# A change to a kernel

A Trainium2 kernel in Tile. Each change is traced through the code before it is run; then its result is given, and at the end why.

## The inputs

From the reference program:

~~~python
D_MODEL = 1024
BATCH = 1
SEQ = 1024
DEPTH = 1
CONV_WIDTH = D_MODEL // 2
RWKV_WIDTH = D_MODEL - CONV_WIDTH
RWKV_HEAD = 64
RWKV_HEADS = RWKV_WIDTH // RWKV_HEAD
CONV_K = 31
DECAY_LORA = 64
A_LORA = 64
GATE_LORA = 160
D_FF = 2816
FFN_CONV_K = 3
N_RWKV_IN = 3 * RWKV_WIDTH + DECAY_LORA + A_LORA + GATE_LORA
N_IN = 2 * CONV_WIDTH + N_RWKV_IN
RWKV_SPLITS = (RWKV_WIDTH, 2 * RWKV_WIDTH, 3 * RWKV_WIDTH,
               3 * RWKV_WIDTH + DECAY_LORA, 3 * RWKV_WIDTH + DECAY_LORA + A_LORA)
RMS_EPS = 1e-6
LN_EPS = 1e-5
LNX_EPS = 64e-5
kernel_name = 'hymba_conformer_rwkv7_convffn_adaln'
_drawn_inputs = setup_inputs
def setup_inputs(seed: int = 0) -> dict:
    key = jax.random.key(seed)
    ks = jax.random.split(key, 32)
    L = DEPTH
    nrm = lambda k, shape, s: jax.random.normal(k, shape, jnp.float32) * s
    return {
        'x': nrm(ks[0], (BATCH, SEQ, D_MODEL), 1.0),
        'c': nrm(ks[1], (BATCH, D_MODEL), 1.0),
        'ada_w': nrm(ks[2], (L, D_MODEL, 6 * D_MODEL), 0.5 * D_MODEL ** -0.5),
        'ada_b': nrm(ks[3], (L, 6 * D_MODEL), 0.02),
        'mix_pre_g': 1.0 + nrm(ks[4], (L, D_MODEL), 0.05),
        'mix_post_g': 1.0 + nrm(ks[5], (L, D_MODEL), 0.05),
        'w_in': nrm(ks[6], (L, D_MODEL, N_IN), D_MODEL ** -0.5),
        'conv_dw_w': nrm(ks[7], (L, CONV_K, CONV_WIDTH), CONV_K ** -0.5),
        'conv_dw_b': nrm(ks[8], (L, CONV_WIDTH), 0.02),
        'conv_ln_g': 1.0 + nrm(ks[9], (L, CONV_WIDTH), 0.05),
        'conv_ln_b': nrm(ks[10], (L, CONV_WIDTH), 0.02),
        'rwkv_mu': jax.random.uniform(ks[11], (L, N_RWKV_IN), jnp.float32),
        'w0': jax.random.uniform(ks[12], (L, RWKV_WIDTH), jnp.float32, minval=-5.0, maxval=1.0),
        'w2': nrm(ks[13], (L, DECAY_LORA, RWKV_WIDTH), 0.5 * DECAY_LORA ** -0.5),
        'a0': nrm(ks[14], (L, RWKV_WIDTH), 0.5),
        'a2': nrm(ks[15], (L, A_LORA, RWKV_WIDTH), 0.5 * A_LORA ** -0.5),
        'g2': nrm(ks[16], (L, GATE_LORA, RWKV_WIDTH), GATE_LORA ** -0.5),
        'k_k': 0.85 + nrm(ks[17], (L, RWKV_WIDTH), 0.05),
        'k_a': 1.0 + nrm(ks[18], (L, RWKV_WIDTH), 0.05),
        'r_k': nrm(ks[19], (L, RWKV_HEADS, RWKV_HEAD), 0.1),
        'lnx_g': 1.0 + nrm(ks[20], (L, RWKV_WIDTH), 0.05),
        'lnx_b': nrm(ks[21], (L, RWKV_WIDTH), 0.02),
        'w_out': nrm(ks[22], (L, D_MODEL, D_MODEL), D_MODEL ** -0.5),
        'ffn_pre_g': 1.0 + nrm(ks[23], (L, D_MODEL), 0.05),
        'ffn_post_g': 1.0 + nrm(ks[24], (L, D_MODEL), 0.05),
        'w_up': nrm(ks[25], (L, D_MODEL, 2 * D_FF), D_MODEL ** -0.5),
        'ffn_dw_w': nrm(ks[26], (L, FFN_CONV_K, 2 * D_FF), FFN_CONV_K ** -0.5),
        'ffn_dw_b': nrm(ks[27], (L, 2 * D_FF), 0.02),
        'w_down': nrm(ks[28], (L, D_FF, D_MODEL), D_FF ** -0.5),
    }
def setup_inputs(seed=0):
    import zlib
    import numpy as np
    out = dict(_drawn_inputs(seed))
    spreads = {}
    factors = {'mix_pre_g': 2.736,
     'mix_post_g': 3.394,
     'conv_dw_b': 7.297,
     'conv_ln_g': 15.844,
     'conv_ln_b': 38.348,
     'w2': 4.748,
     'k_k': 34.796,
     'k_a': 4.057,
     'lnx_g': 19.837,
     'lnx_b': 52.64,
     'ffn_pre_g': 2.963,
     'ffn_post_g': 4.189,
     'ffn_dw_b': 7.504}
    for name, (base, spread) in spreads.items():
        noise = np.random.default_rng([zlib.crc32(name.encode()), seed]).standard_normal(out[name].shape)
        drawn = base * np.exp(spread * noise) if base else spread * noise
        out[name] = __import__('jax').numpy.asarray(drawn.astype(out[name].dtype))
    for name, factor in factors.items():
        out[name] = (out[name] * factor).astype(out[name].dtype)
    return out
~~~

## The kernel

This version passes the check below.

~~~python
import math
import numpy as np
import concourse.bass as bass
import concourse.tile as tile
from concourse import mybir
F32 = mybir.dt.float32
F32R = mybir.dt.float32r
I32 = mybir.dt.int32
AF = mybir.ActivationFunctionType
ALU = mybir.AluOpType
PSUM = bass.MemoryType.PSUM
DRAM = bass.MemoryType.DRAM
P = 128
D = 1024
T = 1024
HT = 512
NK = D // P
QK = 4
NT = 2
CH = 2
ET = 128
CW = 512
NQ = 7
NFF = 2816
NU = NFF // P
NM = 2 * NU
KC = 31
DEC = math.exp(-0.5)
C38 = math.sqrt(3 / 8)
_cols = {}
_n = 0
for _name, _k in (("c", 8), ("ada_b", 48), ("mix_pre_g", 8), ("mix_post_g", 8),
                  ("ffn_pre_g", 8), ("ffn_post_g", 8), ("conv_w", 4 * KC), ("conv_b", 4),
                  ("ln_g", 4), ("ln_b", 4), ("mu", 15), ("w0", 4), ("a0", 4), ("k_k", 4),
                  ("k_a", 4), ("r_k", 4), ("lnx_g", 4), ("lnx_b", 4), ("ffn_w", 3 * NM),
                  ("ffn_b", NM)):
    _cols[_name] = _n
    _n += _k
NPV = _n
_cc = {}
_m = 0
for _name, _k in (("ident", 128), ("bones", 128), ("cblk", 128), ("nmean", 1), ("m_mq", 65),
                  ("m_off", 64), ("ones", 1), ("hind", 2)):
    _cc[_name] = _m
    _m += _k
NCC = _m
def constants():
    t = np.zeros((P, NCC), np.float32)
    i = np.arange(P)
    t[:, _cc["ident"]:_cc["ident"] + 128] = np.eye(P)
    blk = (i[:, None] // 64 == i[None, :] // 64).astype(np.float32)
    t[:, _cc["bones"]:_cc["bones"] + 128] = blk
    t[:, _cc["cblk"]:_cc["cblk"] + 128] = np.eye(P) - blk / 64
    t[:, _cc["nmean"]] = -1.0 / CW
    s, u = i[:, None] % 64, np.arange(64)[None, :]
    t[:, _cc["m_mq"] + 1:_cc["m_mq"] + 65] = u >= s
    t[:, _cc["m_off"]:_cc["m_off"] + 64] = u // 16 > s // 16
    t[:, _cc["ones"]] = 1
    t[:64, _cc["hind"]] = 1
    t[64:, _cc["hind"] + 1] = 1
    return t
def build(nc, tc, I, O):
    V, S, G = nc.vector, nc.scalar, nc.gpsimd
    cp = tc.alloc_tile_pool(name="const", bufs=1)
    wp = tc.alloc_tile_pool(name="w", bufs=3)
    dr = tc.alloc_tile_pool(name="dr", bufs=1, space=DRAM)
    hp = tc.alloc_tile_pool(name="hp", bufs=8)
    x0p = tc.alloc_tile_pool(name="x0p", bufs=1)
    def slot(pool, tag, name, n=HT, bufs=1, dt=F32):
        return pool.tile([P, n], dt, name=f"{tag}_{name}", tag=tag, bufs=bufs)
    x0 = [slot(x0p, "x", f"0_{k}", bufs=8) for k in range(NK)]
    pv = cp.tile([P, NPV], F32, name="pv")
    cst = cp.tile([P, NCC], F32, name="cst")
    w2a2 = cp.tile([P, 512], F32, name="w2a2")
    first = lambda: tc.high_priority(offset=1000000)
    with first():
        for k in range(NK):
            nc.sync.dma_start(x0[k], I["xT"][0, k])
            if k == 1:
                nc.sync.dma_start(pv, I["pv"])
            if k == 5:
                nc.sync.dma_start(cst, I["cst"])
    def col(name, j=0, n=1):
        o = _cols[name] + j
        return pv[:, o:o + n]
    def cc(name, n):
        return cst[:, _cc[name]:_cc[name] + n]
    ident, bones, cblk = (cc(n, 128) for n in ("ident", "bones", "cblk"))
    nmean = cc("nmean", 1).broadcast_to([P, P])
    m_a, m_mq, m_off = cc("m_mq", 64), cc("m_mq", 65)[:, 1:], cc("m_off", 64)
    ones, hind = cc("ones", 1), cc("hind", 2)
    EPS_RMS, EPS_LN, EPS_LNX = 1e-6, 1e-5, 64e-5
    small = cp.tile([P, 5], F32, name="small")
    oka, ZERO = small[:, 0:4], small[:, 4:5]
    V.memset(ZERO, 0.0)
    om = cp.tile([P, 15], F32, name="om")
    V.tensor_scalar(om, col("mu", 0, 15), -1.0, 1.0, ALU.mult, ALU.add)
    V.tensor_scalar(oka, col("k_a", 0, 4), -0.5, 1.0, ALU.mult, ALU.add)
    mod = cp.tile([P, 48], F32, name="mod")
    sc = cp.tile([P, 8], F32, name="sc")
    V.tensor_scalar(sc, col("c", 0, 8), 0.5, None, ALU.mult)
    th = mod[:, 0:8]
    S.activation(th, sc, AF.Tanh, bias=ZERO)
    V.scalar_tensor_tensor(sc, th, 1.0, sc, ALU.add, ALU.mult)
    for name, j, n in (("w0", 0, 4), ("a0", 0, 4), ("k_a", 0, 4), ("conv_w", 0, 4 * KC),
                       ("ln_g", 0, 4), ("ln_b", 0, 4), ("ffn_w", 0, 3 * NU), ("ffn_b", 0, NU)):
        V.tensor_scalar(col(name, j, n), col(name, j, n), 0.5, None, ALU.mult)
    carry_q = cp.tile([P, 15], F32, name="carry_q")
    carry_z = cp.tile([P, NM, 2], F32, name="carry_z")
    ps_pool = tc.alloc_tile_pool(name="ps", bufs=1, space=PSUM)
    def bank(name, tag="s", bufs={"m": 2, "s": 2, "w": 2, "c": 1, "y": 1}):
        return ps_pool.tile([P, 512], F32, name=name, tag=tag, bufs=bufs[tag])
    def weight(src, name, n=512, pool=wp, bufs=3, e=G):
        w = slot(pool, "w", name, n, bufs)
        nc.sync.dma_start(w, src)
        hi = slot(pool, "wh", name, n, bufs, F32R)
        S.copy(hi, w)
        lo = slot(pool, "wl", name, n, bufs, F32R)
        e.tensor_tensor(lo, w, hi.bitcast(F32), ALU.subtract)
        return hi, lo
    spare = iter(())
    clock = [0.0]
    threads = []
    class Counted:
        def matmul(self, out, w, x, start, stop):
            cols, half = x.free_size(), w.partition_size() <= 64
            clock[0] += (cols if x.dtype == F32R else 4 * cols) / 2400 / (2 if half else 1)
            return nc.tensor.matmul(out, w, x, start=start, stop=stop)
        def transpose(self, out, in_, identity):
            clock[0] += 0.1
            return nc.tensor.transpose(out=out, in_=in_, identity=identity)
    TE = Counted()
    def spawn(g):
        threads.append([clock[0], g])
    def tick():
        for t in list(threads):
            if t[0] <= clock[0]:
                with first():
                    d = next(t[1], None)
                if d is None:
                    threads.remove(t)
                else:
                    t[0] = clock[0] + d
    def run(g):
        while True:
            try:
                next(g)
            except StopIteration as e:
                return e.value
    def mix(g):
        while True:
            try:
                wake = clock[0] + next(g)
            except StopIteration as e:
                return e.value
            tick()
            while clock[0] < wake:
                clock[0] = max(clock[0], min([wake] + [t[0] for t in threads]))
                tick()
    def project(ps, src, x, name, n=P, k0=0, k1=None, *args):
        K = len(x)
        for k0 in range(k0, k1 or K, 4):
            kn = min(4, K - k0)
            wh, wl = weight(src[:, k0 * n:(k0 + kn) * n], f"{name}_{k0}", kn * n, *args)
            next(spare, None)
            for k in range(k0, k0 + kn):
                o = slice((k - k0) * n, (k - k0 + 1) * n)
                xh, xl = x[k]
                TE.matmul(ps, wh[:, o], xh, start=k == 0, stop=False)
                TE.matmul(ps, wh[:, o], xl, start=False, stop=False)
                TE.matmul(ps, wl[:, o], xh, start=False, stop=k == K - 1)
                if (k - k0) % QK == QK - 1:
                    yield 0
    def rstd(acc, name, rhs, nh, scale, epsv, guard=None, tag="x", b="m"):
        cps = bank(f"c_{name}", b)
        for tt in range(4):
            TE.matmul(cps[:, tt * nh:(tt + 1) * nh], acc[:, tt * P:(tt + 1) * P], rhs, start=True, stop=True)
        r = cp.tile([P, 4 * nh], F32, name=f"r_{name}", tag=f"rs{tag}", bufs=2)
        x, t = (cp.tile([P, 4 * nh], F32, name=f"{z}_{name}", tag=f"{z}{tag}", bufs=1) for z in ("rx", "rt"))
        if guard is None:
            V.tensor_scalar(x, cps[:, :4 * nh], scale, epsv, ALU.mult, ALU.add)
        else:
            V.tensor_scalar(x, cps[:, :4 * nh], scale, guard * guard, ALU.mult, ALU.max)
        V.tensor_scalar(r.bitcast(I32), x.bitcast(I32), -0.5, float(0x5f3759df), ALU.mult, ALU.add)
        for _ in range(2):
            V.scalar_tensor_tensor(t, r, C38, x, ALU.mult, ALU.mult)
            V.tensor_tensor(t, t, r, ALU.mult)
            V.scalar_tensor_tensor(t, t, -10 / 3 * C38, t, ALU.add, ALU.mult)
            V.scalar_tensor_tensor(r, t, 15 / 8, r, ALU.add, ALU.mult)
        return r
    def bcast(r, name, nh, rx=None, b="m"):
        rb = bank(f"rb_{name}", b)
        if nh > 1:
            rx = rx.rearrange("p (a j) -> p a j", a=4)
            V.tensor_copy(rx.rearrange("p a (h j) -> p (a h) j", h=nh), r.unsqueeze(2).broadcast_to([P, 4 * nh, P // nh]))
        for tt in range(4):
            lt = rx[:, tt] if nh > 1 else r[:, tt:tt + 1].broadcast_to([P, P])
            TE.matmul(rb[:, tt * P:(tt + 1) * P], lt, ident, start=True, stop=True)
        return rb
    def sumsq(tiles, name, pool):
        acc = slot(pool, "xa", name)
        for k, t in enumerate(tiles):
            sq = acc if k == 0 else slot(pool, "sq", f"{name}{k}", bufs=2)
            S.activation(sq, t, AF.Square, bias=ZERO)
            if k:
                V.tensor_tensor(acc, acc, sq, ALU.add)
        return acc
    def h_slot(name, dt=F32R):
        return slot(hp, "hl", name, HT, 9, dt)
    def modulate(x, g, b, name, e=None):
        hh = slot(hp, "hh", name, HT, 8, F32R)
        S.activation(hh, x, AF.Identity, scale=g, bias=b)
        V.tensor_scalar(x, x, g, b, ALU.mult, ALU.add)
        hl = h_slot(name)
        (e or G).tensor_tensor(hl, x, hh.bitcast(F32), ALU.subtract)
        return hh, hl
    def load_h(src, name):
        x = h_slot(f"x{name}", F32)
        nc.sync.dma_start(x, src)
        return x
    with first():
        rb = bcast(rstd(sumsq(x0, "x0", x0p), "x0", ones, 1, 1.0 / D, EPS_RMS), "x0", 1)
    gm = mod[:, 8:16]
    def ada_cols(j, src, name, pool, tag, bufs, apool, atag, b="m", share=()):
        acc = slot(apool, atag, name, bufs=2 if share else 1)
        accs = [acc]
        for k in range(NK):
            w = slot(pool, tag, f"ad{name}_{k}", bufs=bufs)
            nc.sync.dma_start(w, src[k])
            if k % 8 in share:
                t = slot(apool, atag + "s", f"{name}_{k}", bufs=4)
                S.activation(t, w, AF.Identity, scale=sc[:, k:k + 1], bias=ZERO)
                if len(accs) == 1:
                    accs.append(t)
                else:
                    G.tensor_tensor(accs[1], accs[1], t, ALU.add)
            elif k == 0:
                V.tensor_scalar(acc, w, sc[:, 0:1], None, ALU.mult)
            else:
                V.scalar_tensor_tensor(acc, w, sc[:, k:k + 1], acc, ALU.mult, ALU.add)
            yield
        yield
        yield
        ps = bank(f"adr{name}", b)
        if share:
            V.tensor_tensor(acc, acc, accs[1], ALU.add)
        for m in range(4):
            TE.matmul(ps[:, m:m + 1], acc[:, m * P:(m + 1) * P], ones, start=True, stop=True)
        V.tensor_tensor(mod[:, j:j + 4], ps[:, 0:4], col("ada_b", j, 4), ALU.add)
    h = [None] * NK
    started = {}
    def start(z):
        for part in (1, 0):
            j = part * 8 + 4 * z
            for _ in ada_cols(j, I["ada1"][part, z], f"a{part}{z}", x0p, "aw", 16, x0p, "aa", share=(2, 5)):
                pass
            if part == 1:
                V.scalar_tensor_tensor(gm[:, 4 * z:4 * z + 4], mod[:, j:j + 4], 1.0, col("mix_pre_g", 4 * z, 4), ALU.add, ALU.mult)
        for k in range(4 * z, 4 * z + 4):
            i = V.tensor_tensor(x0[k], x0[k], rb, ALU.mult)
            if z:
                tc.keep_in_program_order(i)
        for k in range(4 * z, 4 * z + 4):
            h[k] = modulate(x0[k], gm[:, k:k + 1], mod[:, k:k + 1], f"0_{k}", (V, G)[k % 2])
    with first():
        start(0)
    for i, (m, tag) in enumerate(zip((8, 10, 11, 12, 13, 14), "sswwcy")):
        started[m] = bank(f"p_first{m}", tag)
        run(project(started[m], I["w_in"][m], h, f"first{m}", P, 0, 4, x0p, 6, (G, V)[i % 2]))
    nc.sync.dma_start(w2a2, I["w2a2"])
    with first():
        start(1)
    x0p.release()
    cv = tc.alloc_tile_pool(name="cv", bufs=1, side="right")
    rw = tc.alloc_tile_pool(name="rw", bufs=1, reuse_waits="tile")
    wk = tc.alloc_tile_pool(name="wk", bufs=1, reuse_waits="tile")
    tmp_pool = [rw]
    filler = [iter(())]
    def tmp(name, n=HT, dt=F32):
        return tmp_pool[0].tile([P, HT + 2], dt, name=f"q_{name}", tag="q", bufs=NQ)[:, :n]
    H0, H1 = slice(0, 64), slice(64, 128)
    HS = ((H0, 0), (H1, 1))
    mixed = [dr.tile([8, P, HT], F32, name=f"mx{half}") for half in range(2)]
    sd = [dr.tile([2, 2, 8, 64, 64], F32, name=f"sd{i}") for i in range(2)]
    def in_tile(h, m, name, n=P):
        k0 = 4 if m in started else 0
        ps = started.pop(m) if k0 else bank(f"p_{name}", "m")
        yield from project(ps[:n], I["w_in"][m] if n == P else I["w_inl"], h, name, n, k0)
        return ps
    def shifted(ps, half, j, outs, n=P):
        q = tmp(f"s{half}_{j}", HT + 1)
        if half == 0:
            G.memset(q[:n, 0:1], 0.0)
        else:
            G.tensor_copy(q[:n, 0:1], carry_q[:n, j:j + 1])
        S.activation(q[:n, 1:], ps[:n], AF.Identity, scale=col("mu", j)[:n], bias=ZERO[:n])
        w = HT // len(outs)
        for i, out in enumerate(outs):
            a, b = ps[:n, i * w:(i + 1) * w], q[:n, i * w:(i + 1) * w]
            if len(out.shape) == 3:
                a, b = (t.rearrange("p (h t) -> p h t", t=ET) for t in (a, b))
            V.scalar_tensor_tensor(out, a, om[:n, j:j + 1], b, ALU.mult, ALU.add)
        if half == 0:
            G.tensor_copy(carry_q[:n, j:j + 1], q[:n, HT:HT + 1])
        next(filler[0], None)
    ud = [[dr.tile([P, HT], F32, name=f"u{half}_{ct}") for ct in range(4)] for half in range(2)]
    def glu(h, half, ct):
        pg = yield from in_tile(h, 2 * ct + 1, f"ug{half}_{ct}")
        sg = tmp(f"sg{half}_{ct}")
        S.activation(sg, pg, AF.Tanh, scale=0.5, bias=ZERO)
        pu = yield from in_tile(h, 2 * ct, f"u{half}_{ct}")
        u = tmp(f"u{half}_{ct}")
        V.scalar_tensor_tensor(u, sg, 1.0, pu, ALU.add, ALU.mult)
        nc.sync.dma_start(ud[half][ct], u)
        next(filler[0], None)
    def conv(half, accs, taps):
        cw = lambda ct, k: col("conv_w", ct * KC + k)
        def load(ct):
            u = slot(cv, "cu3" if ct == 3 else "cu", f"{half}_{ct}", 30 + HT)
            if half == 0:
                G.memset(u[:, 0:30], 0.0)
            else:
                nc.sync.dma_start(u[:, 0:30], ud[0][ct][:, HT - 30:])
            nc.sync.dma_start(u[:, 30:], ud[half][ct])
            accs[ct] = slot(cv, "cacc", f"{half}_{ct}", bufs=4)
            return u
        def vector():
            for ct in range(3):
                u, acc = load(ct), accs[ct]
                yield V.tensor_scalar(acc, u[:, 0:HT], cw(ct, 0), col("conv_b", ct), ALU.mult, ALU.add)
                for k in range(1, KC):
                    yield V.scalar_tensor_tensor(acc, u[:, k:k + HT], cw(ct, k), acc, ALU.mult, ALU.add)
        def scalar():
            u, acc = load(3), accs[3]
            yield S.activation(acc, u[:, 0:HT], AF.Identity, scale=cw(3, 0), bias=col("conv_b", 3))
            for k in range(1, KC):
                t = slot(cv, "ctmp", f"{half}_{k}", bufs=2)
                i = S.activation(t, u[:, k:k + HT], AF.Identity, scale=cw(3, k), bias=ZERO)
                G.tensor_tensor(acc, acc, t, ALU.add)
                yield i
        v, s = vector(), scalar()
        n = 0
        while n < 3 * KC:
            for j in range(taps):
                i = next(v, None)
                if i is not None and j == 0:
                    tc.keep_in_program_order(i)
                if n % 3 == 0:
                    i = next(s, None)
                    if i is not None:
                        tc.keep_in_program_order(i)
                n += 1
            if n >= 3 * KC:
                done.add(f"v{half}")
            yield
    def conv_norm(accs, half, b="s"):
        yield from until(f"v{half}")
        s = slot(cv, "cu", f"s{half}", 30 + HT)[:, :HT]
        V.tensor_tensor(s, accs[0], accs[1], ALU.add)
        V.tensor_tensor(s, s, accs[2], ALU.add)
        V.tensor_tensor(s, s, accs[3], ALU.add)
        yield 5
        mean = bank(f"cm{half}", b)
        TE.matmul(mean, nmean, s, start=True, stop=True)
        s2 = slot(cv, "cu3", f"s2{half}", 30 + HT)[:, :HT]
        for ct in range(4):
            V.tensor_tensor(accs[ct], accs[ct], mean, ALU.add)
            sq = s2 if ct == 0 else slot(cv, "ctmp", f"sq{half}_{ct}", bufs=2)
            S.activation(sq, accs[ct], AF.Square, bias=ZERO)
            if ct:
                G.tensor_tensor(s2, s2, sq, ALU.add)
        yield 9
        rs = rstd(s2, f"cv{half}", ones, 1, 1.0 / CW, EPS_LN, tag="c", b=b)
        yield 4
        rb = bcast(rs, f"cv{half}", 1, b=b)
        for ct in range(4):
            V.tensor_tensor(accs[ct], accs[ct], rb, ALU.mult)
            t = slot(cv, "ctmp", f"th{half}_{ct}", bufs=2)
            S.activation(t, accs[ct], AF.Tanh, scale=col("ln_g", ct), bias=col("ln_b", ct))
            S.activation(accs[ct], accs[ct], AF.Identity, scale=col("ln_g", ct), bias=col("ln_b", ct))
            V.scalar_tensor_tensor(accs[ct], t, 1.0, accs[ct], ALU.add, ALU.mult)
            nc.sync.dma_start(mixed[half][ct], accs[ct])
        done.add(f"n{half}")
    def lora(h, half):
        la = rw.tile([P, HT], F32, name=f"la{half}", tag="la", bufs=1)
        shifted((yield from in_tile(h, 8, f"la{half}")), half, 12, [la])
        S.activation(la[:64], la[:64], AF.Tanh, bias=ZERO[:64])
        return la
    def split_in(x, hh, hl):
        S.copy(hh, x)
        V.tensor_tensor(hl, x, hh.bitcast(F32), ALU.subtract)
        return hh, hl
    def split3(t, x, low):
        S.copy(t, x)
        V.tensor_tensor(t[low], x[low], t[low].bitcast(F32), ALU.subtract)
    gated = [dr.tile([4, P, HT], F32, name=f"gt{half}") for half in range(2)]
    def gate_in(h, half):
        gd = tmp(f"gd{half}")
        shifted((yield from in_tile(h, 9, f"gd{half}")), half, 13, [gd])
        S.activation(gd, gd, AF.Tanh, scale=0.5, bias=ZERO)
        V.tensor_scalar(gd, gd, 0.5, 0.5, ALU.mult, ALU.add)
        gh, gl = split_in(gd, tmp(f"gh{half}", dt=F32R), tmp(f"gl{half}", dt=F32R))
        ge = tmp(f"ge{half}")[:96]
        shifted((yield from in_tile(h, 0, f"ge{half}", 96)), half, 14, [ge], 96)
        S.activation(ge, ge, AF.Tanh, scale=0.5, bias=ZERO[:96])
        V.tensor_scalar(ge, ge, 0.5, 0.5, ALU.mult, ALU.add)
        e3 = tmp(f"e3{half}", dt=F32R)[:96]
        split3(e3, ge, slice(32, 64))
        return gh, gl, e3
    def gate_out(parts, half):
        gh, gl, e3 = parts
        wh, wl = weight(I["g2a"], f"g2{half}")
        g2b = slot(wp, "w", f"g2b{half}", bufs=3)[:96]
        nc.sync.dma_start(g2b, I["g2b"])
        w3 = slot(wp, "wh", f"g23{half}", HT, 3, F32R)[:96]
        split3(w3, g2b, slice(64, 96))
        for p in range(4):
            gb = bank(f"gt{half}{p}", "m")
            o = slice(p * P, (p + 1) * P)
            TE.matmul(gb, wh[:, o], gh, start=True, stop=False)
            TE.matmul(gb, wh[:, o], gl, start=False, stop=False)
            TE.matmul(gb, wl[:, o], gh, start=False, stop=False)
            TE.matmul(gb, w3[:, o], e3, start=False, stop=True)
            t = tmp(f"gt{half}_{p}")
            S.copy(t, gb)
            nc.sync.dma_start(gated[half][p], t)
    v3 = lambda t: t.rearrange("p (c t) -> p c t", c=8)
    flat = lambda t: t.rearrange("p i t -> p (i t)")
    bmask = lambda m, r, k: m[r].unsqueeze(1).broadcast_to([m[r].shape[0], k, 64])
    def in_heads(h, half):
        kvr = [[rw.tile([P, 2, 4, ET], F32, name=f"{x}{half}{i}", tag=x, bufs=2) for x in "kvr"] for i in range(2)]
        for p in range(4):
            for x in range(3):
                shifted((yield from in_tile(h, 10 + 3 * p + x, f"{'kvr'[x]}{half}{p}")), half, (4, 8, 0)[x] + p,
                        [kvr[i][x][:, :, p] for i in range(2)])
        return kvr
    class Step:
        pass
    def prep(s, kvr, la, sa):
        n, e = s.e, s.e
        k, v, r_ = (flat(t[:, e % 2]) for t in kvr[e % 4 // 2])
        s.v = v
        pairs = [(p, slice(p * ET, (p + 1) * ET)) for p in range(4)]
        las = la[:, e % 4 * ET:(e % 4 + 1) * ET]
        ps = bank(f"w{n}")
        cs = slot(rw, "einv", f"cs{n}")
        for p, o in pairs:
            TE.matmul(ps[:, o], w2a2[0:64, p * P:(p + 1) * P], las[0:64], start=True, stop=True)
        for p, o in pairs:
            S.activation(cs[:, o], ps[:, o], AF.Tanh, scale=0.5, bias=col("w0", p))
        ps = bank(f"a{n}")
        a_ = slot(rw, "a", n)
        for p, o in pairs:
            TE.matmul(ps[:, o], w2a2[64:128, p * P:(p + 1) * P], las[64:128], start=True, stop=True)
        sq = slot(rw, "t", f"ksq{n}", bufs=NT)
        for p, o in pairs:
            S.activation(sq[:, o], k[:, o], AF.Square, scale=col("k_k", p), bias=ZERO)
        for p, o in pairs:
            S.activation(a_[:, o], ps[:, o], AF.Tanh, scale=0.5, bias=col("a0", p))
        for c in range(8):
            V.tensor_tensor_scan(v3(cs)[:, c], ones.broadcast_to([P, 64]), v3(cs)[:, c], 0.0, ALU.add, ALU.add)
        ep = rw.tile([P, 8, 65], F32, name=f"ep{n}", tag="ep", bufs=1)
        G.memset(ep[:, :, 0:1], 1.0)
        S.activation(ep[:, :, 1:65], v3(cs), AF.Exp, scale=-DEC / 2, bias=ZERO)
        einv = cs
        S.activation(einv, cs, AF.Exp, scale=DEC / 2, bias=ZERO)
        e3, eprev = ep[:, :, 1:65], ep[:, :, 0:64]
        s.pc = pc = wk.tile([P, 8], F32, name=f"pc{n}", tag="pc", bufs=3)
        V.tensor_copy(pc, ep[:, :, 64])
        yield 2.5
        rs = rstd(sq, f"kk{n}", hind, 2, 1.0, ZERO, guard=1e-12, tag="k", b="s")
        m_ = slot(rw, "t", f"m{n}", bufs=NT)
        for p, o in pairs:
            S.activation(m_[:, o], a_[:, o], AF.Identity, scale=col("k_a", p), bias=oka[:, p:p + 1])
        yield 4
        rb = bcast(rs, f"kk{n}", 2, slot(rw, "t", f"kx{n}", bufs=NT), "s")
        kkn = slot(rw, "kkn", n)
        for p, o in pairs:
            V.scalar_tensor_tensor(kkn[:, o], k[:, o], col("k_k", p), rb[:, o], ALU.mult, ALU.mult)
        G.tensor_tensor(k, m_, k, ALU.mult)
        s.rkp = rkp = wk.tile([P, 8, 3, 64], F32, name=f"rkp{n}", tag="rkp", bufs=3)
        bk = wk.tile([P, 8, 2, 64], F32, name=f"bk{n}", tag="bk", bufs=2)
        G.tensor_tensor(rkp[:, :, 0, :], v3(r_), e3, ALU.mult)
        for r, hh in HS:
            V.tensor_tensor(rkp[r, :, 1 + hh, :], v3(kkn)[r], eprev[r], ALU.mult)
        for r, hh in HS:
            V.tensor_tensor(bk[r, :, 1 - hh, :], v3(k)[r], v3(einv)[r], ALU.mult)
        V.scalar_tensor_tensor(a_, a_, 1.0, kkn, ALU.add, ALU.mult)
        for r, hh in HS:
            V.scalar_tensor_tensor(bk[r, :, hh, :], v3(a_)[r], -0.5, v3(einv)[r], ALU.mult, ALU.mult)
        yield 6
        s.at = at = wk.tile([P, 8, 64], F32, name=f"at{n}", tag="at", bufs=3)
        s.mq = mq = wk.tile([P, 8, 2, 64], F32, name=f"mq{n}", tag="mq", bufs=3)
        for c in range(0, 8, 4):
            cs4 = slice(c, c + 4)
            for r, hh, o in ((H0, 0, H1), (H1, 1, H0)):
                ps = bank(f"s{n}_{c}{hh}", "w").rearrange("p (c x t) -> p c x t", c=4, x=2)
                for d in range(4):
                    TE.matmul(ps[:, d], bk[r, c + d], rkp[r, c + d, 0:2 + hh:1 + hh, :], start=True, stop=True)
                V.tensor_tensor(at[r, cs4], ps[r, :, 1, :], bmask(m_a, r, 4), ALU.mult)
                V.tensor_tensor(mq[:, cs4, hh, :], ps[:, :, 0, :], bmask(m_mq, slice(0, P), 4), ALU.mult)
                V.tensor_tensor(rkp[o, cs4, 1 + hh, :], ps[o, :, 1, :], bmask(m_a, o, 4), ALU.mult)
            if c == 0:
                for p, o in pairs:
                    V.scalar_tensor_tensor(r_[:, o], r_[:, o], col("r_k", p), k[:, o], ALU.mult, ALU.mult)
            yield 2.5
        for r, hh in HS:
            nc.sync.dma_start(sa[hh].rearrange("c s t -> s c t"), at[r])
        ps = bank(f"bo{n}")
        TE.matmul(ps, bones, r_, start=True, stop=True)
        bv = slot(rw, "t", f"bv{n}", bufs=NT)
        V.tensor_tensor(bv, ps, v, ALU.mult)
        s.bv = dr.tile([P, HT], F32, name=f"bvd{n}", tag="bvd", bufs=6)
        nc.sync.dma_start(s.bv, bv)
        bf = bk.rearrange("p c x t -> p c (x t)")
        G.tensor_tensor(bf, bf, pc.unsqueeze(2).broadcast_to([P, 8, P]), ALU.mult)
        yield 3
        s.bkt = wk.tile([P, 8, P], F32, name=f"bkt{n}", tag="bkt", bufs=3)
        for c in range(0, 8, 4):
            tb = bank(f"tb{n}_{c}", "w").rearrange("p (c j) -> p c j", c=4)
            for d in range(4):
                TE.transpose(out=tb[:, d], in_=bf[:, c + d], identity=ident)
            S.copy(s.bkt[:, c:c + 4], tb)
        G.tensor_tensor(at, at, bmask(m_off, slice(0, P), 8), ALU.mult)
        done.add(f"p{e}")
    def inverse(e, sa, sdg):
        B = 64
        ab = wk.tile([B, 272], F32, name=f"ab{e}", tag="ab", bufs=1)
        ab3 = ab[:, 0:256].rearrange("p (s t) -> p s t", t=16)
        sa5 = sa.rearrange("q c (b s) (e t) -> b e (q c) s t", b=4, e=4)
        for b in range(4):
            nc.sync.dma_start(ab3[b * 16:b * 16 + 16], sa5[b, b])
        dp = wk.tile([B, 272], F32, name=f"dm{e}", tag="dm", bufs=1)
        G.memset(dp, 0.0)
        G.memset(dp[:, 0:256:17], 1.0)
        dm = dp[:, 0:256].rearrange("p (s t) -> p s t", t=16)
        def blocks(t, n):
            v = t.rearrange("p (b x) -> p b x", x=17 * n)[:, :, 0:16 * n]
            return v.rearrange("p b (s t) -> p b s t", t=16)[:, :, :, 0:n]
        a4, d4 = blocks(ab, 4), blocks(dp, 4)
        for s_ in range(3):
            nr, ncol = 3 - s_, s_ + 1
            sh = [B, 4, nr, ncol]
            tv = slot(wk, "dx", f"dt{e}_{s_}")[:B, :4 * nr * ncol].rearrange("p (j a b) -> p j a b", j=4, a=nr)
            V.tensor_tensor(tv, a4[:, :, s_, s_ + 1:4].unsqueeze(3).broadcast_to(sh),
                            d4[:, :, s_, 0:ncol].unsqueeze(2).broadcast_to(sh), ALU.mult)
            V.tensor_tensor(d4[:, :, s_ + 1:4, 0:ncol], d4[:, :, s_ + 1:4, 0:ncol], tv, ALU.add)
        for n in (4, 8):
            a2, d2 = blocks(ab, 2 * n), blocks(dp, 2 * n)
            j = 8 // n
            y = None
            for x in range(2):
                t = slot(wk, "dx", f"dx{e}_{n}{x}")[:B, :j * n ** 3].rearrange("p (j r c s) -> p j r c s", j=j, r=n, c=n)
                for i in range(j):
                    if x == 0:
                        u, v = a2[:, i, 0:n, n:2 * n].rearrange("p s r -> p r s"), d2[:, i, 0:n, 0:n]
                    else:
                        u, v = d2[:, i, n:2 * n, n:2 * n], y[:, i]
                    V.tensor_tensor(t[:, i], u.unsqueeze(2).broadcast_to([B, n, n, n]),
                                    v.rearrange("p s c -> p c s").unsqueeze(1).broadcast_to([B, n, n, n]), ALU.mult)
                if x == 0:
                    y = slot(wk, "rs", f"dy{e}_{n}", 256)[:B, :j * n * n].rearrange("p (j r c) -> p j r c", j=j, r=n)
                o = d2[:, :, n:2 * n, 0:n] if x else y
                V.tensor_reduce(out=o, in_=t, op=ALU.add, axis=mybir.AxisListType.X)
        V.tensor_copy(ab3.rearrange("p s t -> p t s"), dm)
        for x, t in enumerate((dm, ab3)):
            sx = sdg[x].rearrange("q c (b r) (e t) -> b e (q c) r t", b=4, e=4)
            for b in range(4):
                nc.sync.dma_start(sx[b, b], t[b * 16:b * 16 + 16])
    def merge(s, sdg):
        dd = wk.tile([P, 2, 8, 64], F32, name=f"dd{s.e}", tag="bk", bufs=2)
        for x in range(2):
            for r, hh in HS:
                nc.sync.dma_start(dd[r, x], sdg[x, hh].rearrange("c r t -> r c t"))
        pb = bank(f"pt{s.e}", "w").rearrange("p (c t) -> p c t", c=8)
        for c in range(8):
            for r, hh in HS:
                TE.matmul(pb[r, c], s.at[r, c], dd[r, 0, c], start=True, stop=True)
        S.copy(dd[:, 0], pb)
        for st in range(3):
            yield 1.8
            hb = bank(f"hn{s.e}_{st}", "w").rearrange("p (c t) -> p c t", c=8)
            for c in range(8):
                for r, hh in HS:
                    TE.matmul(hb[r, c], dd[r, 0, c], s.at[r, c] if st else dd[r, 1, c], start=True, stop=True)
            V.tensor_tensor(s.at, hb, dd[:, 1], ALU.add)
    def values(s):
        vb = bank(f"vb{s.e}", "w").rearrange("p (c i) -> p c i", c=8)
        for c in range(8):
            TE.matmul(vb[H1, c], s.v[H0, c * 64:(c + 1) * 64], cblk[H0, 0:64], start=True, stop=True)
            TE.matmul(vb[H0, c], s.v[H1, c * 64:(c + 1) * 64], cblk[H1, 64:128], start=True, stop=True)
        s.uv = wk.tile([P, 8, 2, 64], F32, name=f"uv{s.e}", tag="uv", bufs=2)
        for r, x in ((H1, 0), (H0, 1)):
            S.copy(s.uv[r, :, x, :], vb[r])
    def chain(s, zv):
        if zv is None:
            zv = wk.tile([P, 4, 2, 64], F32, name="zv0", tag="zv", bufs=2)
            for r, hh in HS:
                V.memset(zv[r, :, hh, :], 0.0)
        s.ys = wk.tile([P, 4, ET], F32, name=f"ys{s.e}", tag="ys", bufs=2)
        uv, pc = (t.rearrange(f"p (j c) {'x t' if len(t.shape) > 2 else ''} -> p j c {'x t' if len(t.shape) > 2 else ''}", c=2) for t in (s.uv, s.pc))
        for c in range(2):
            n = f"{s.e}_{c}"
            for r, x in ((H1, 0), (H0, 1)):
                S.copy(zv[r, :, x, :], uv[r, :, c, x, :])
            last = s.e == 7 and c == 1
            if not last:
                zn = wk.tile([P, 4, 2, 64], F32, name=f"zv{n}", tag="zv", bufs=2)
                zp = wk.tile([P, 4, 64], F32, name=f"zp{n}", tag="zp", bufs=1)
                for r, hh in HS:
                    G.tensor_tensor(zp[r], zv[r, :, hh, :], pc[r, :, c].unsqueeze(2).broadcast_to([64, 4, 64]), ALU.mult)
            jobs = [(j, 2 * j + c) for j in range(4)]
            cb = bank(f"ch{n}", "c").rearrange("p (x i t) -> p x i t", x=2, i=4)
            yb = bank(f"y{n}", "y").rearrange("p (x i t) -> p x i t", x=2, i=4)[:, 0]
            rs = wk.tile([P, 4, 64], F32, name=f"rs{n}", tag="rs", bufs=1)
            for r, hh in HS:
                for j, ci in jobs:
                    TE.matmul(cb[r, 0, j], s.rkp[:, ci, 1 + hh, :], zv[:, j, hh, :], start=True, stop=True)
            V.tensor_copy(rs[H0], cb[H0, 0])
            S.copy(rs[H1], cb[H1, 0])
            yield CH
            for r, hh in HS:
                for j, ci in jobs:
                    TE.matmul(cb[r, 1, j], s.at[r, ci], rs[r, j], start=True, stop=True)
            V.tensor_copy(uv[H0, :, c, 0, :], cb[H0, 1])
            S.copy(uv[H1, :, c, 1, :], cb[H1, 1])
            yield CH
            if not last:
                for r, hh in HS:
                    for j, ci in jobs:
                        TE.matmul(yb[r, j], s.bkt[:, ci, r], uv[:, j, c, hh, :], start=True, stop=True)
                for r, hh in HS:
                    V.tensor_tensor(zn[r, :, hh, :], yb[r], zp[r], ALU.add)
            for r, hh in HS:
                for j, ci in jobs:
                    TE.matmul(cb[r, 0, j], uv[:, j, c, hh, :], s.mq[:, ci, hh, :], start=True, stop=False)
                    TE.matmul(cb[r, 0, j], zv[r, j, hh, :], s.rkp[r, ci, 0, :], start=False, stop=True)
            S.copy(s.ys[:, :, c * 64:(c + 1) * 64], cb[:, 0])
            if not last:
                zv = zn
                yield CH
        return zv
    def finish(s):
        n, half = s.e, s.e // 4
        ys = flat(s.ys)
        t0 = s.e % 4 * ET
        ysq = slot(rw, "t", f"ysq{n}", bufs=NT)
        S.activation(ysq, ys, AF.Square, bias=ZERO)
        yield 2.5
        rs = rstd(ysq, f"y{n}", hind, 2, 1.0 / 64, EPS_LNX, tag="y", b="s")
        yield 4
        rb = bcast(rs, f"y{n}", 2, slot(rw, "t", f"yx{n}", bufs=NT), "s")
        bv = slot(rw, "t", f"bvl{n}", bufs=NT)
        nc.sync.dma_start(bv, s.bv)
        gt = slot(rw, "t", f"gtl{n}", bufs=NT)
        nc.sync.dma_start(gt.rearrange("p (j t) -> p j t", j=4), gated[half][:, :, t0:t0 + ET].rearrange("j p t -> p j t"))
        V.tensor_tensor(ys, ys, rb, ALU.mult)
        for p in range(4):
            o = slice(p * ET, (p + 1) * ET)
            V.scalar_tensor_tensor(ys[:, o], ys[:, o], col("lnx_g", p), bv[:, o], ALU.mult, ALU.add)
            V.scalar_tensor_tensor(ys[:, o], ys[:, o], col("lnx_b", p), gt[:, o], ALU.add, ALU.mult)
        nc.sync.dma_start(mixed[half][4:8, :, t0:t0 + ET].rearrange("j p t -> p j t"), s.ys)
    x1d = [[dr.tile([P, HT], F32, name=f"x1{half}_{k}") for k in range(8)] for half in range(2)]
    gpm, gf, gpf = mod[:, 16:24], mod[:, 32:40], mod[:, 40:48]
    def gains():
        V.tensor_tensor(gpm, mod[:, 16:24], col("mix_post_g", 0, 8), ALU.mult)
        V.scalar_tensor_tensor(gf, mod[:, 32:40], 1.0, col("ffn_pre_g", 0, 8), ALU.add, ALU.mult)
    def mix_in(half):
        xs = [load_h(mixed[half][k], f"o{half}{k}") for k in range(8)]
        return [split_in(x, slot(hp, "hh", f"o{half}{k}", HT, 8, F32R), h_slot(f"o{half}{k}")) for k, x in enumerate(xs)]
    def acts_in(j):
        x = slot(fa, "ax", f"{j}", bufs=3)
        nc.sync.dma_start(x, ad[j])
        return split_in(x, slot(fa, "ah", f"0_{j}", HT, NU, F32R), slot(fa, "al", f"0_{j}", HT, NU, F32R))
    md = [[dr.tile([P, HT], F32, name=f"md{half}_{m}") for m in range(8)] for half in range(2)]
    def square_sum(acc, x, k, name):
        if k == 0:
            acc = tmp(f"acc{name}")
            S.activation(acc, x, AF.Square, bias=ZERO)
        else:
            sq = tmp(f"sq{name}{k}")
            S.activation(sq, x, AF.Square, bias=ZERO)
            V.tensor_tensor(acc, acc, sq, ALU.add)
        return acc
    def x_rstd(half, out):
        acc = None
        for k in range(NK):
            x = tmp(f"xs{half}_{k}")
            nc.sync.dma_start(x, I["xT"][half, k])
            acc = square_sum(acc, x, k, f"x{half}")
            yield 2
        yield 3
        out.append(rstd(acc, f"x{half}", ones, 1, 1.0 / D, EPS_RMS, b="s"))
    def out_proj(half, ins):
        acc = None
        for m in range(8):
            ps = bank(f"o{half}{m}", "m")
            yield from project(ps, I["w_out"][m], ins, f"o{half}{m}")
            t = tmp(f"m{half}_{m}")
            S.copy(t, ps)
            nc.sync.dma_start(md[half][m], t)
            acc = square_sum(acc, t, m, f"o{half}")
        return acc
    def channel_in(half, acc, b):
        yield 2.5
        rs = rstd(acc, f"m{half}", ones, 1, 1.0 / D, EPS_RMS, b=b)
        yield 4
        rb = bcast(rs, f"m{half}", 1, b=b)
        ts = [load_h(md[half][k], f"f{half}_{k}") for k in range(8)]
        xs = []
        for k in range(8):
            while len(xs) < min(k + 4, 8):
                xs.append(tmp(f"xr{half}_{len(xs)}"))
                nc.sync.dma_start(xs[-1], I["xT"][half, len(xs) - 1])
            t = ts[k]
            V.scalar_tensor_tensor(t, t, gpm[:, k:k + 1], rb, ALU.mult, ALU.mult)
            V.tensor_tensor(t, t, xs[k], ALU.add)
            nc.sync.dma_start(x1d[half][k], t)
            acc = square_sum(acc, t, k, f"f{half}")
        yield 18
        rs = rstd(acc, f"f{half}", ones, 1, 1.0 / D, EPS_RMS, b=b)
        yield 4
        rb = bcast(rs, f"f{half}", 1, b=b)
        for t in ts:
            V.tensor_tensor(t, t, rb, ALU.mult)
        yield 3
        return [modulate(t, gf[:, k:k + 1], mod[:, 24 + k:25 + k], f"f{half}_{k}") for k, t in enumerate(ts)]
    def up_tile(h, half, m):
        ps = bank(f"up{half}{m}", "m")
        yield from project(ps, I["w_up"][m], h, f"up{half}{m}")
        z = tmp(f"z{half}_{m}", HT + 2)
        if half == 0:
            G.memset(z[:, 0:2], 0.0)
        else:
            G.tensor_copy(z[:, 0:2], carry_z[:, m])
        S.copy(z[:, 2:], ps)
        if half == 0:
            G.tensor_copy(carry_z[:, m], z[:, HT:HT + 2])
        a = tmp(f"za{half}_{m}")
        fw = lambda k: col("ffn_w", 3 * m + k)
        S.activation(a, ps, AF.Identity, scale=fw(2), bias=col("ffn_b", m))
        V.scalar_tensor_tensor(a, z[:, 1:HT + 1], fw(1), a, ALU.mult, ALU.add)
        V.scalar_tensor_tensor(a, z[:, 0:HT], fw(0), a, ALU.mult, ALU.add)
        next(filler[0], None)
        return a
    ad = [dr.tile([P, HT], F32, name=f"act{j}") for j in range(NU)]
    def up(h, half):
        acts = []
        for j in range(NU):
            g_ = yield from up_tile(h, half, j)
            t = tmp(f"th{half}_{j}")
            S.activation(t, g_, AF.Tanh, bias=ZERO)
            V.scalar_tensor_tensor(g_, t, 1.0, g_, ALU.add, ALU.mult)
            v_ = yield from up_tile(h, half, NU + j)
            V.tensor_tensor(g_, g_, v_, ALU.mult)
            if half == 0:
                nc.sync.dma_start(ad[j], g_)
            else:
                ah = slot(fa, "ah", f"{half}_{j}", HT, NU, F32R)
                al = slot(fa, "al", f"{half}_{j}", HT, NU, F32R)
                S.copy(ah, g_)
                V.tensor_tensor(al, g_, ah.bitcast(F32), ALU.subtract)
                acts.append((ah, al))
        return acts
    def down(acts, half):
        fs, xs = [], []
        acc = slot(mo, "xa", f"d{half}")
        for m in range(8):
            ps = bank(f"d{half}{m}", "m")
            yield from project(ps, I["w_down"][m], acts, f"dn{half}{m}")
            t = slot(mo, "mo", f"f{half}_{m}", bufs=8)
            sq = acc if m == 0 else tmp(f"sqd{half}{m}")
            S.activation(sq, ps, AF.Square, bias=ZERO)
            V.tensor_scalar(t, ps, gpf[:, m:m + 1], None, ALU.mult)
            if m:
                V.tensor_tensor(acc, acc, sq, ALU.add)
            fs.append(t)
            xs.append(slot(fa, "x1", f"{half}_{m}", bufs=8))
            nc.sync.dma_start(xs[-1], x1d[half][m])
        rb = bcast(rstd(acc, f"d{half}", ones, 1, 1.0 / D, EPS_RMS, b="s"), f"d{half}", 1, b="s")
        rs = slot(fa, "rs", f"{half}")
        S.copy(rs, rb)
        for k in range(8):
            e = G if k % 3 == 2 else V
            e.tensor_tensor(fs[k], fs[k], rs if e is G else rb, ALU.mult)
            e.tensor_tensor(fs[k], fs[k], xs[k], ALU.add)
            nc.sync.dma_start(O["out"][half, k], fs[k])
    sas = [dr.tile([2, 8, 64, 64], F32, name=f"sa{i}") for i in range(2)]
    done = set()
    state = [None]
    def until(*names):
        while not done.issuperset(names):
            yield 0.5
    def unit(s, kvr, la):
        e = s.e
        yield from prep(s, kvr, la, sas[e % 2])
        yield 2
        inverse(e, sas[e % 2], sd[e % 2])
        yield 14
        yield from merge(s, sd[e % 2])
        yield from until(*[f"c{e - 2}"] * (e > 1))
        values(s)
        done.add(f"u{e}")
    def units(es, kvr, la):
        for e in es:
            yield from until(*[f"c{e - 3}"] * (e > 2), *[f"p{e - 1}"] * (e > 0))
            steps[e] = Step()
            steps[e].e = e
            spawn(unit(steps[e], kvr, la))
    steps = {}
    def chains():
        for e in range(8):
            yield from until(f"u{e}", *[f"f{e - 2}"] * (e > 1))
            yield 1.5
            state[0] = yield from chain(steps[e], state[0])
            done.add(f"c{e}")
    def finishes():
        for e in range(8):
            yield from until(f"c{e}")
            yield from finish(steps[e])
            done.add(f"f{e}")
    ada = lambda gs: (x for g in gs for z in range(2)
                      for x in ada_cols(16 + 8 * g + 4 * z, I["ada2"][g, z], f"b{g}{z}", wp, "w", 3, cv, "acc"))
    PE = tc.manual_schedule(engines={mybir.EngineType.PE})
    PE.__enter__()
    la = mix(lora(h, 0))
    kvr = mix(in_heads(h, 0))
    for g in (chains(), finishes(), units(range(4), kvr, la)):
        spawn(g)
    zero = tmp("zero", HT)
    V.memset(zero, 0.0)
    for i in range(2):
        for j in range(2):
            nc.sync.dma_start(sd[i][j].rearrange("h c r t -> (h c r t)").rearrange("(p f) -> p f", p=P), zero)
    rx1 = []
    spawn(x_rstd(1, rx1))
    gates = mix(gate_in(h, 0))
    spare = ada(range(3))
    for ct in range(4):
        mix(glu(h, 0, ct))
        if ct == 0:
            gate_out(gates, 0)
    xs = [load_h(I["xT"][1, k], f"1_{k}") for k in range(NK)]
    rb = bcast(rx1[0], "x1", 1)
    for x in xs:
        V.tensor_tensor(x, x, rb, ALU.mult)
    h = [modulate(x, gm[:, k:k + 1], mod[:, k:k + 1], f"1_{k}") for k, x in enumerate(xs)]
    mix(iter([6]))
    accs = [None] * 4
    filler[0] = conv(0, accs, 7)
    spawn(conv_norm(accs, 0))
    la = mix(lora(h, 1))
    gates = mix(gate_in(h, 1))
    mix(glu(h, 1, 0))
    gate_out(gates, 1)
    mix(until("u3"))
    kvr = mix(in_heads(h, 1))
    spawn(units(range(4, 8), kvr, la))
    for ct in range(1, 4):
        mix(glu(h, 1, ct))
    for _ in filler[0]:
        pass
    mix(0.7 for _ in spare)
    gains()
    mix(until("n0", "f3"))
    oin = mix_in(0)
    mix(iter([6]))
    acc = mix(out_proj(0, oin))
    h = mix(channel_in(0, acc, "m"))
    accs = [None] * 4
    spare = ada((3,))
    filler[0] = conv(1, accs, 3)
    spawn(conv_norm(accs, 1))
    mix(up(h, 0))
    mix(until("n1", "f7"))
    PE.__exit__(None, None, None)
    V.tensor_tensor(gpf, mod[:, 40:48], col("ffn_post_g", 0, 8), ALU.mult)
    oin = mix_in(1)
    cv.release()
    wk.release()
    rw.release()
    mo = tc.alloc_tile_pool(name="mo", bufs=1, side="right", reuse_waits="tile")
    fa = tc.alloc_tile_pool(name="fa", bufs=1, reuse_waits="tile")
    tmp_pool[0] = fa
    acc = run(out_proj(1, oin))
    acts = [acts_in(j) for j in range(NU)]
    h = run(channel_in(1, acc, "s"))
    run(down(acts, 0))
    run(down(run(up(h, 1)), 1))
    for pool in (fa, mo, ps_pool, hp, dr, wp, cp):
        pool.release()
def layout(inp):
    a = {k: np.asarray(v) for k, v in inp.items()}
    c = np.ascontiguousarray
    vec = lambda v: v.reshape(-1, P).T
    mu = a["rwkv_mu"][0]
    mu = np.concatenate([vec(mu[:1664 + 128]), np.pad(np.tile(mu[1792:], 3), (0, 32)).reshape(P, 1)], 1)
    taps = lambda w: w.reshape(w.shape[0], -1, P).transpose(2, 1, 0).reshape(P, -1)
    pv = np.concatenate([
        vec(a["c"][0]), vec(a["ada_b"][0]), vec(a["mix_pre_g"][0]), vec(a["mix_post_g"][0]),
        vec(a["ffn_pre_g"][0]), vec(a["ffn_post_g"][0]), taps(a["conv_dw_w"][0]),
        vec(a["conv_dw_b"][0]), vec(a["conv_ln_g"][0]), vec(a["conv_ln_b"][0]), mu,
        vec(a["w0"][0]), vec(a["a0"][0]), vec(a["k_k"][0]), vec(a["k_a"][0]),
        vec(a["r_k"][0].reshape(-1)), vec(a["lnx_g"][0]), vec(a["lnx_b"][0]),
        taps(a["ffn_dw_w"][0]), vec(a["ffn_dw_b"][0])], 1)
    mt = lambda w: w.reshape(w.shape[0] // P, P, -1, P).transpose(2, 1, 0, 3).reshape(-1, P, w.shape[0])
    w_in = a["w_in"][0]
    cols = []
    for t in range(4):
        cols += [t, 4 + t]
    cols += [20, 21]
    for p in range(4):
        cols += [12 + p, 16 + p, 8 + p]
    win = mt(w_in[:, :22 * P])[cols]
    winl = w_in[:, 22 * P:].reshape(8, P, 1, 32).transpose(1, 0, 2, 3).repeat(3, 2).reshape(P, 768)
    ada = a["ada_w"][0]
    am = ada.reshape(8, P, 6, 2, HT).transpose(2, 3, 0, 1, 4)
    ada1, ada2 = am[:2], am[2:]
    return {
        "pv": c(pv), "cst": constants(),
        "w2a2": c(np.concatenate([a["w2"][0], a["a2"][0]], 0)),
        "g2a": c(a["g2"][0][:128]), "g2b": np.tile(a["g2"][0][128:], (3, 1)),
        "xT": c(a["x"][0].T.reshape(8, P, 2, HT).transpose(2, 0, 1, 3)),
        "ada1": c(ada1), "ada2": c(ada2), "w_in": c(win), "w_inl": c(winl),
        "w_out": c(mt(a["w_out"][0])), "w_up": c(mt(a["w_up"][0])),
        "w_down": c(mt(a["w_down"][0])),
    }
def kernel(**inputs):
    import concourse.bacc as bacc
    from concourse.bass_utils import run_bass_kernel_spmd
    arrays = layout(inputs)
    nc = bacc.Bacc("TRN2", target_bir_lowering=False, num_devices=1)
    I = {n: nc.dram_tensor(n, a.shape, mybir.dt.from_np(a.dtype), kind="ExternalInput").ap() for n, a in arrays.items()}
    O = {"out": nc.dram_tensor("out", (2, 8, P, HT), F32, kind="ExternalOutput").ap()}
    with tile.TileContext(nc, schedule_with_timeline_sim=True) as tc:
        build(nc, tc, I, O)
    r = run_bass_kernel_spmd(nc, [arrays], core_ids=[0])
    o = np.asarray(r.results[0]["out"])
    return np.ascontiguousarray(o.transpose(0, 3, 1, 2).reshape(1, T, D))
~~~

## The check

Each version is built for the chip and then run in the instruction-level simulator with its race detector on. The run must end, and the outputs must be finite and agree with the reference within bounds. A version can fail by a data race, a semaphore race, a deadlock, NaN or inf, wrong values, a read of memory that it has not written, or a refusal by the build. The simulator fills memory that was never written with NaN and refuses most reads of bytes that still belong to an earlier tile. Tile gives a tile its slot at its first write; tiles of one tag take their slots in the order in which the code first writes them, while other ready work may be reordered; a deadlock over slots is found when the kernel is built. The race detector takes semaphore waits and drains, with what follows from them, as order. Queue order serves between TensorE's matmuls and transposes, except in the row-tile case below; on another engine it does not order a compute instruction's write after an earlier compute instruction's read, whatever the distance. It also counts as data races, when nothing orders them, two engines on one PSUM bank and 32-partition quadrant, reads included; two matmuls from different row tiles of one tiling mode into one bank and quadrant; and two Pool instructions in which different Q7 cores both read or both write the same 16 partitions, the cores being counted from each operand's start partition. A wait on an engine's compute instruction covers its earlier compute instructions. Most reads of SBUF or PSUM bytes last written under another tensor's name are refused, padding included.

## Change 1, to the kernel above

~~~diff
--- before.py
+++ after.py
@@ -119,6 +119,7 @@
         e.tensor_tensor(lo, w, hi.bitcast(F32), ALU.subtract)
         return hi, lo
     spare = iter(())
+    filler = [iter(())]
     clock = [0.0]
     threads = []
     class Counted:
@@ -163,6 +164,7 @@
             kn = min(4, K - k0)
             wh, wl = weight(src[:, k0 * n:(k0 + kn) * n], f"{name}_{k0}", kn * n, *args)
             next(spare, None)
+            next(filler[0], None)
             for k in range(k0, k0 + kn):
                 o = slice((k - k0) * n, (k - k0 + 1) * n)
                 xh, xl = x[k]
@@ -275,7 +277,6 @@
     rw = tc.alloc_tile_pool(name="rw", bufs=1, reuse_waits="tile")
     wk = tc.alloc_tile_pool(name="wk", bufs=1, reuse_waits="tile")
     tmp_pool = [rw]
-    filler = [iter(())]
     def tmp(name, n=HT, dt=F32):
         return tmp_pool[0].tile([P, HT + 2], dt, name=f"q_{name}", tag="q", bufs=NQ)[:, :n]
     H0, H1 = slice(0, 64), slice(64, 128)
@@ -302,7 +303,6 @@
             V.scalar_tensor_tensor(out, a, om[:n, j:j + 1], b, ALU.mult, ALU.add)
         if half == 0:
             G.tensor_copy(carry_q[:n, j:j + 1], q[:n, HT:HT + 1])
-        next(filler[0], None)
     ud = [[dr.tile([P, HT], F32, name=f"u{half}_{ct}") for ct in range(4)] for half in range(2)]
     def glu(h, half, ct):
         pg = yield from in_tile(h, 2 * ct + 1, f"ug{half}_{ct}")
@@ -312,7 +312,6 @@
         u = tmp(f"u{half}_{ct}")
         V.scalar_tensor_tensor(u, sg, 1.0, pu, ALU.add, ALU.mult)
         nc.sync.dma_start(ud[half][ct], u)
-        next(filler[0], None)
     def conv(half, accs, taps):
         cw = lambda ct, k: col("conv_w", ct * KC + k)
         def load(ct):
@@ -342,13 +341,9 @@
         n = 0
         while n < 3 * KC:
             for j in range(taps):
-                i = next(v, None)
-                if i is not None and j == 0:
-                    tc.keep_in_program_order(i)
+                next(v, None)
                 if n % 3 == 0:
-                    i = next(s, None)
-                    if i is not None:
-                        tc.keep_in_program_order(i)
+                    next(s, None)
                 n += 1
             if n >= 3 * KC:
                 done.add(f"v{half}")
@@ -741,7 +736,6 @@
         S.activation(a, ps, AF.Identity, scale=fw(2), bias=col("ffn_b", m))
         V.scalar_tensor_tensor(a, z[:, 1:HT + 1], fw(1), a, ALU.mult, ALU.add)
         V.scalar_tensor_tensor(a, z[:, 0:HT], fw(0), a, ALU.mult, ALU.add)
-        next(filler[0], None)
         return a
     ad = [dr.tile([P, HT], F32, name=f"act{j}") for j in range(NU)]
     def up(h, half):
@@ -821,7 +815,7 @@
             done.add(f"f{e}")
     ada = lambda gs: (x for g in gs for z in range(2)
                       for x in ada_cols(16 + 8 * g + 4 * z, I["ada2"][g, z], f"b{g}{z}", wp, "w", 3, cv, "acc"))
-    PE = tc.manual_schedule(engines={mybir.EngineType.PE})
+    PE = tc.manual_schedule(engines={mybir.EngineType.PE, mybir.EngineType.DVE})
     PE.__enter__()
     la = mix(lora(h, 0))
     kvr = mix(in_heads(h, 0))
@@ -847,7 +841,7 @@
     h = [modulate(x, gm[:, k:k + 1], mod[:, k:k + 1], f"1_{k}") for k, x in enumerate(xs)]
     mix(iter([6]))
     accs = [None] * 4
-    filler[0] = conv(0, accs, 7)
+    filler[0] = conv(0, accs, 3)
     spawn(conv_norm(accs, 0))
     la = mix(lora(h, 1))
     gates = mix(gate_in(h, 1))
@@ -869,7 +863,7 @@
     h = mix(channel_in(0, acc, "m"))
     accs = [None] * 4
     spare = ada((3,))
-    filler[0] = conv(1, accs, 3)
+    filler[0] = conv(1, accs, 2)
     spawn(conv_norm(accs, 1))
     mix(up(h, 0))
     mix(until("n1", "f7"))
~~~

### Trace

1. The hunks, in order.
   - `filler = [iter(())]` moves up beside `spare`; `next(filler[0], None)` enters `project`, once per weight chunk.
   - The calls in `shifted`, `glu` and `up_tile` go.
   - `conv` drops its two `tc.keep_in_program_order(i)` calls. Buffers: tags "cu", "cu3", "cacc", "ctmp".
   - `manual_schedule` takes DVE as well as PE, so every Vector instruction traced between `__enter__` and `__exit__` issues as traced.
   - `taps` goes 7 to 3 for half 0 and 3 to 2 for half 1.

2. Name scope. `project` closes over `filler` in `build`, and it is set before the first `project` call. The early runs on `started[m]` meet an empty iterator. Closed.

3. Does `conv` still do all its taps? `taps=3`: 31 calls, n reaches 93. The vector side yields 93 times (3*31). The scalar side advances at n=0,3,...,90, 31 times. `taps=2`: 47 calls reach n=94; the extra trip gets None from both. Half 1 of the inputs has lora 2 chunks, gate 4, glu 16, heads 24, above 31, and `for _ in filler[0]` drains the rest. `up` half 0 has 44 tiles of 2 chunks, 88 calls, above 47. `done.add("v0")` falls in the last call, after every tap is traced. Closed.

4. Do the conv buffers have writers? `load(ct)` reads `ud[half][ct]` and, for half 1, the tail of `ud[0][ct]`. For half 0 all four `glu` calls precede `filler[0] = conv(0, accs, 3)`. For half 1 the `glu` calls with half 1 precede `until("n0", "f3")`. "cu" has one slot: tile ct+1 is first written after the last tap of ct is traced. `conv_norm` waits for `v{half}` before taking "cu" again. Closed.

5. Without `keep_in_program_order`, is data order lost? Data dependences remain Tile's own; the scalar side's `acc` chain is ACT to Pool with tracked accesses. Vector order is now fixed by the manual schedule. Closed.

6. What does the DVE manual order add? A data dependence always points back in the trace, so program order cannot break it. A slot wait may point forward: a tile's first write waits for the release of an older tile whose last reader may be traced later. Unscheduled DVE could let other Vector work overtake; now it cannot. The tags shared between main code and threads need checking.

7. Tag "q", 7 slots. Worst point in half 0: gh, gl, e3, the `x_rstd` acc, sg, x, sq, which is 7. In `channel_in`: four xr, acc, sq, which is 6. Closed.

8. Tags "rkp", "at", "mq", "pc", "bkt" have 3 slots and `units` waits for `c{e-3}`; "uv" waits for `c{e-2}`; "ys" for `f{e-2}`. "k", "v", "r" have 2 slots each, and main runs `mix(until("u3"))` before `in_heads(h, 1)`. Closed.

9. Tag "la": `la = rw.tile([P, HT], F32, name=f"la{half}", tag="la", bufs=1)`. One slot. The first write of la1 is the DVE `scalar_tensor_tensor` in `shifted(..., half, 12, [la])`. The last readers of la0 are the PE matmuls `las[0:64]` and `las[64:128]` in the first segment of `prep` for e=3. `la = mix(lora(h, 1))` stands before `mix(until("u3"))`. Is prep 3 traced before la1 is written?

10. The clock. Each main tick follows 12 matmuls of 512 F32R columns: 12*512/2400 = 2.56 µs, plus what threads issue. After the threads are spawned, main runs `gate_in` (2 tiles, 4 ticks), four `glu` calls (8 tiles, 16 ticks), `gate_out` without ticks, `mix(iter([6]))` with a few finer ticks, then lora's 2 ticks. la1 is written at about tick 25.

11. Prep pace. The yields 2.5, 4, 6, 2.5, 2.5, 3 cost 1, 2, 3, 1, 1, 2 ticks: 10 in all, perhaps 9 when thread work stretches a tick. `units` requires `p{e-1}`, sees it a tick later, and the spawned unit starts the tick after, since `for t in list(threads)` is a snapshot. Starts: about 2, 14, 26, 38. With 11 per unit prep 3 still starts near 35, and it needs `c0` too. So la1's first write is traced some ten ticks before la0's last read, and at about prep 2's start.

12. Follow it. DVE reaches la1's write and waits for la0's slot. The slot is freed only by prep 3's matmuls on PE, traced later. PE is in program order too, so all PE work between must run first. That includes the `hn` matmuls of `merge`, which read `s.at` written by `V.tensor_tensor(s.at, hb, dd[:, 1], ALU.add)`, a DVE instruction behind la1. It also includes prep 2's `bcast`, whose lhs is a DVE `tensor_copy`. Main adds its own: the la1 bank "m" and the next gate bank "m" both await DVE reads, so the third in_tile has no bank. PE waits on DVE, DVE on the slot, the slot on PE. A cycle.

13. Why did the earlier version pass this point? DVE was not manual, so the la1 write could sit while rstd, merge and gate instructions of DVE overtook it until prep 3 had read la0. The change removes precisely that freedom; the code has no wait on prep 3 before `lora(h, 1)`.

14. A second place: rw tag "t", `NT=2`. In `finish`, bvl and gtl are both live while the DVE loop alternates `lnx_g` on bv and `lnx_b` on gt. If prep's `m_` or `ksq` is live then, gtl has no slot: bvl waits for the later `lnx_g` columns, and `m_` for the Pool product on k, held by the later DVE `kkn`. `c{e}` triggers both `finish(e)` and `unit(e+3)`, so the overlap is plausible, but depends on tick phase.

15. wk tag "rs", one slot, is shared by `chain` (held over one yield) and `inverse`'s y. A forward wait is possible; the matmul that frees it needs no later DVE work of its own, so the harm depends on what PE work lies between.

16. Ranking. The "la" cycle follows from the ordering of the trace by a wide margin and comes first; the "t" overlap is possible only. No race, unwritten read or wrong value was found. The forecast is a deadlock over slots, found when the kernel is built.

Verdict before the run: it deadlocks (chance of passing: 9 in 100).

### Result

The version deadlocked.

~~~text
DeadlockException: Deadlock detected!
Tile cu_0_1_3597 (needed by I-3598, InstMemset from kernel.py::320) is waiting for a slot of tag 'cu' of pool 'cv' (bufs=1); all of that tag's slots are held by cu_0_0_2101.
Tile ep3_2971 (needed by I-2972, InstMemset from kernel.py::458) is waiting for a slot of tag 'ep' of pool 'rw' (bufs=1); all of that tag's slots are held by ep2_2264.
Tile dm3_3330 (needed by I-3331, InstMemset from kernel.py::529) is waiting for a slot of tag 'dm' of pool 'wk' (bufs=1); all of that tag's slots are held by dm2_2901.
Tile la1_2090 (needed by I-2273, InstTensorScalarPtr from kernel.py::303) is waiting for a slot of tag 'la' of pool 'rw' (bufs=1); all of that tag's slots are held by la0_546.
Tile w_ug1_0_4_2638 (needed by I-2639, InstDMACopy from kernel.py::115) is waiting for a slot of tag 'w' of pool 'w' (bufs=3); all of that tag's slots are held by w_adb10_0_2402, w_adb10_1_2502, w_adb10_2_2559.
If the tiles on a line above must be live at the same time, raise bufs= for their tag or give some of them another tag.
  line 929, in kernel: with tile.TileContext(nc, schedule_with_timeline_sim=True) as tc:
~~~

## Trying a fix

Steps 9 to 12 already found this fault. The message has la1_2090, needed by I-2273, waiting for tag 'la', bufs=1, held by la0_546; ep3_2971 shows prep 3 still ahead. By the printed sizes a second buffer hardly fits, so the writer moves behind "u3". Steps 14 and 15 name the same slip in "t" and "rs".

~~~diff
--- before.py
+++ after.py
@@ -555,5 +555,5 @@
                                     v.rearrange("p s c -> p c s").unsqueeze(1).broadcast_to([B, n, n, n]), ALU.mult)
                 if x == 0:
-                    y = slot(wk, "rs", f"dy{e}_{n}", 256)[:B, :j * n * n].rearrange("p (j r c) -> p j r c", j=j, r=n)
+                    y = slot(rw, "kkn", f"dy{e}_{n}", 256)[:B, :j * n * n].rearrange("p (j r c) -> p j r c", j=j, r=n)
                 o = d2[:, :, n:2 * n, 0:n] if x else y
                 V.tensor_reduce(out=o, in_=t, op=ALU.add, axis=mybir.AxisListType.X)
@@ -640,7 +640,7 @@
         ys = flat(s.ys)
         t0 = s.e % 4 * ET
+        yield 2.5
         ysq = slot(rw, "t", f"ysq{n}", bufs=NT)
         S.activation(ysq, ys, AF.Square, bias=ZERO)
-        yield 2.5
         rs = rstd(ysq, f"y{n}", hind, 2, 1.0 / 64, EPS_LNX, tag="y", b="s")
         yield 4
@@ -648,10 +648,12 @@
         bv = slot(rw, "t", f"bvl{n}", bufs=NT)
         nc.sync.dma_start(bv, s.bv)
-        gt = slot(rw, "t", f"gtl{n}", bufs=NT)
-        nc.sync.dma_start(gt.rearrange("p (j t) -> p j t", j=4), gated[half][:, :, t0:t0 + ET].rearrange("j p t -> p j t"))
         V.tensor_tensor(ys, ys, rb, ALU.mult)
         for p in range(4):
             o = slice(p * ET, (p + 1) * ET)
             V.scalar_tensor_tensor(ys[:, o], ys[:, o], col("lnx_g", p), bv[:, o], ALU.mult, ALU.add)
+        gt = slot(rw, "t", f"gtl{n}", bufs=NT)
+        nc.sync.dma_start(gt.rearrange("p (j t) -> p j t", j=4), gated[half][:, :, t0:t0 + ET].rearrange("j p t -> p j t"))
+        for p in range(4):
+            o = slice(p * ET, (p + 1) * ET)
             V.scalar_tensor_tensor(ys[:, o], ys[:, o], col("lnx_b", p), gt[:, o], ALU.add, ALU.mult)
         nc.sync.dma_start(mixed[half][4:8, :, t0:t0 + ET].rearrange("j p t -> p j t"), s.ys)
@@ -844,9 +846,9 @@
     filler[0] = conv(0, accs, 3)
     spawn(conv_norm(accs, 0))
-    la = mix(lora(h, 1))
     gates = mix(gate_in(h, 1))
     mix(glu(h, 1, 0))
     gate_out(gates, 1)
     mix(until("u3"))
+    la = mix(lora(h, 1))
     kvr = mix(in_heads(h, 1))
     spawn(units(range(4, 8), kvr, la))
~~~

After "u3" every read of la0 is traced. In "t" only ksq or m_ now lives across a yield, and finish needs one further slot at a time; "kkn" is used within one segment. No buffer is added, so space stays as it was. Gate, one glu, lora and heads still give 34 filler calls against 31. The remaining risk is another wait that points forward, in a bank or in a phase of the threads that was not counted. Chance of passing: 77 in 100.

The patched version passed the check.

The run confirms that the patched version builds and passes in the simulator; it was not run on a chip. Moving `lora` behind "u3" cures the fault and gives up its overlap with units 2 and 3. DVE stays manual. The "t" and "rs" hunks were not run alone, so whether those tags needed mending is not proven.

## Why change 1 failed

The rule comes from the code: with DVE in `manual_schedule`, a Vector instruction that waits for a slot holds back all Vector work traced after it. If the slot's last reader sits on PE behind a matmul that needs such work, the wait closes a cycle. Before the change only PE was manual, so Vector work could overtake la1's write. Which PE and Vector pair closed the cycle is not in the message; unit 2's `bcast` is one candidate.

On a chip. The build stops while the instructions are being ordered, so no program exists and nothing reaches a chip.

The trace in hindsight. Steps 9 to 12 decided it, and they hold. The tick counts in steps 10 and 11 were estimates; the message's instruction numbers confirm the order they gave, with la1's write at prep 2's start. Of step 12's three blockers the message names none.

Steps 14 and 15 stay open: the patched version changes both places, so its pass does not tell whether either would have closed a cycle.

To carry over. When an engine is put under manual program order, check for each of its first writes into a reused slot that the old tile's last readers are traced earlier, or at least do not depend on later work of that engine; single-slot tags shared between main code and spawned threads come first.
